# Projection stage prologue: the shift half of the first adaptive modulation moves from VectorE to accumulating TensorE matmuls that read the weight ring

A Trainium2 kernel in raw Bass, reviewed for correctness before it was run.

## The reference

~~~python
import math
import jax, jax.numpy as jnp
from jax import lax
import numpy as np
D_MODEL = 1024
BATCH = 1
SEQ = 2048
DEPTH = 1
HEAD_DIM = 64
MIX_WIDTH = D_MODEL
A_WIDTH = MIX_WIDTH // 4
A_HEADS = A_WIDTH // HEAD_DIM
CHUNK = 128
B_WIDTH = MIX_WIDTH // 2
B_HEADS = B_WIDTH // HEAD_DIM
B_KV_HEADS = B_HEADS // 4
KV_WIDTH = B_KV_HEADS * HEAD_DIM
WINDOW = 128
BLOCK = WINDOW
N_BUCKETS = 32
MAX_DISTANCE = 128
C_WIDTH = MIX_WIDTH - A_WIDTH - B_WIDTH
CONV_WIDTH = 31
IN_WIDTH = 2 * A_WIDTH + B_WIDTH + 2 * KV_WIDTH + 2 * C_WIDTH
N_EXPERTS = 32
N_GROUPS = 4
EXPERTS_PER_GROUP = N_EXPERTS // N_GROUPS
TOP_K = 2
D_EXPERT = D_MODEL // 2
MOE_BLOCK = 128
ALPHA = (2 * DEPTH) ** 0.25
BETA = (8 * DEPTH) ** -0.25
LN_EPS = 1e-5
ADA_SCALE = 0.2
NEG_INF = -1e30
kernel_name = 'hybrid_gmlp_swa_conformer_grouped_moe_encoder'
def _layer_norm(x, g, b):
    xf = x.astype(jnp.float32)
    mu = jnp.mean(xf, axis=-1, keepdims=True)
    var = jnp.mean(jnp.square(xf - mu), axis=-1, keepdims=True)
    return ((xf - mu) * lax.rsqrt(var + LN_EPS)).astype(x.dtype) * g + b
def _t5_bucket(rel):
    nb = N_BUCKETS // 2
    max_exact = nb // 2
    ret = jnp.where(rel > 0, nb, 0)
    n = jnp.abs(rel)
    nf = jnp.maximum(n, 1).astype(jnp.float32)
    large = max_exact + (jnp.log(nf / max_exact) / math.log(MAX_DISTANCE / max_exact)
                         * (nb - max_exact)).astype(jnp.int32)
    large = jnp.minimum(large, nb - 1)
    return ret + jnp.where(n < max_exact, n, large)
def _spatial_gating(z, ln_g, ln_b, ws, bs):
    bsz, seq, _ = z.shape
    u, v = jnp.split(z, 2, axis=-1)
    v = _layer_norm(v, ln_g, ln_b).reshape(bsz, seq // CHUNK, CHUNK, A_HEADS, HEAD_DIM)
    mixed = jnp.einsum('hpq,bnqhd->bnphd', ws, v) + bs.T[None, None, :, :, None]
    return u * mixed.reshape(bsz, seq, A_WIDTH)
def _banded_gqa(q, k, v, sink, rel_bias):
    bsz, seq = q.shape[:2]
    nblk = seq // BLOCK
    grp = B_HEADS // B_KV_HEADS
    qb = q.reshape(bsz, nblk, BLOCK, B_KV_HEADS, grp, HEAD_DIM)
    def band(t):
        tp = jnp.pad(t, ((0, 0), (BLOCK, BLOCK), (0, 0), (0, 0)))
        tp = tp.reshape(bsz, nblk + 2, BLOCK, B_KV_HEADS, HEAD_DIM)
        return jnp.concatenate([tp[:, :-2], tp[:, 1:-1], tp[:, 2:]], axis=2)
    kb, vb = band(k), band(v)
    s = jnp.einsum('bnqkgd,bnskd->bnkgqs', qb, kb,
                   preferred_element_type=jnp.float32) * (HEAD_DIM ** -0.5)
    qi = jnp.arange(BLOCK)
    kj = jnp.arange(3 * BLOCK)
    rel = kj[None, :] - BLOCK - qi[:, None]
    bias = rel_bias.astype(jnp.float32)[_t5_bucket(rel)]
    bias = jnp.transpose(bias, (2, 0, 1)).reshape(B_KV_HEADS, grp, BLOCK, 3 * BLOCK)
    kpos = (jnp.arange(nblk)[:, None] - 1) * BLOCK + kj[None, :]
    valid = (kpos >= 0) & (kpos < seq)
    mask = (jnp.abs(rel) <= WINDOW)[None] & valid[:, None, :]
    s = jnp.where(mask[None, :, None, None], s + bias, NEG_INF)
    sink_col = jnp.broadcast_to(sink.astype(jnp.float32).reshape(B_KV_HEADS, grp, 1, 1),
                                s.shape[:-1] + (1,))
    p = jax.nn.softmax(jnp.concatenate([s, sink_col], axis=-1), axis=-1)[..., :-1]
    o = jnp.einsum('bnkgqs,bnskd->bnqkgd', p.astype(vb.dtype), vb)
    return o.reshape(bsz, seq, B_WIDTH)
def _conformer_conv(z, w_dw, b_dw, ln_g, ln_b):
    a, g = jnp.split(z, 2, axis=-1)
    y = a * jax.nn.sigmoid(g)
    pad = CONV_WIDTH // 2
    y = lax.conv_general_dilated(y, w_dw[:, None, :], window_strides=(1,), padding=[(pad, pad)],
                                 dimension_numbers=('NWC', 'WIO', 'NWC'),
                                 feature_group_count=C_WIDTH) + b_dw
    return jax.nn.silu(_layer_norm(y, ln_g, ln_b))
def _route(h, router_w, router_bias):
    scores = jax.nn.sigmoid(jnp.einsum('td,de->te', h, router_w,
                                       preferred_element_type=jnp.float32))
    sel = (scores + router_bias.astype(jnp.float32)).reshape(-1, N_GROUPS, EXPERTS_PER_GROUP)
    group_score = jnp.sum(lax.top_k(sel, TOP_K)[0], axis=-1)
    g_idx = jnp.argmax(group_score, axis=-1).astype(jnp.int32)
    in_group = jnp.take_along_axis(sel, g_idx[:, None, None], axis=1)[:, 0]
    _, local = lax.top_k(in_group, TOP_K)
    expert = (g_idx[:, None] * EXPERTS_PER_GROUP + local).astype(jnp.int32)
    gates = jnp.take_along_axis(scores, expert, axis=1)
    gates = gates / jnp.sum(gates, axis=-1, keepdims=True)
    return expert, gates
def _moe(h, router_w, router_bias, w_gate, w_up, w_down):
    bsz, seq, d = h.shape
    t = bsz * seq
    hf = h.reshape(t, d)
    expert, gates = _route(hf, router_w, router_bias)
    tk = t * TOP_K
    e_flat = expert.reshape(tk)
    tok_flat = jnp.repeat(jnp.arange(t, dtype=jnp.int32), TOP_K)
    g_flat = gates.reshape(tk)
    order = jnp.argsort(e_flat)
    e_s, tok_s, g_s = e_flat[order], tok_flat[order], g_flat[order]
    counts = jnp.bincount(e_flat, length=N_EXPERTS)
    padded = (counts + MOE_BLOCK - 1) // MOE_BLOCK * MOE_BLOCK
    start = jnp.cumsum(counts) - counts
    pend = jnp.cumsum(padded)
    pstart = pend - padded
    dest = pstart[e_s] + jnp.arange(tk, dtype=jnp.int32) - start[e_s]
    n_blocks = -(-tk // MOE_BLOCK) + N_EXPERTS
    rows = n_blocks * MOE_BLOCK
    buf_tok = jnp.zeros((rows,), jnp.int32).at[dest].set(tok_s)
    buf_g = jnp.zeros((rows,), jnp.float32).at[dest].set(g_s)
    block_expert = jnp.minimum(
        jnp.searchsorted(pend, jnp.arange(n_blocks) * MOE_BLOCK, side='right'),
        N_EXPERTS - 1).astype(jnp.int32)
    xin = hf[buf_tok].reshape(n_blocks, MOE_BLOCK, d)
    def expert_block(args):
        xb, e = args
        return (jax.nn.silu(xb @ w_gate[e]) * (xb @ w_up[e])) @ w_down[e]
    yb = lax.map(expert_block, (xin, block_expert))
    out = jnp.zeros((t, d), h.dtype).at[buf_tok].add(
        yb.reshape(rows, d) * buf_g[:, None].astype(h.dtype))
    return out.reshape(bsz, seq, d)
def setup_inputs(seed: int = 0) -> dict:
    key = jax.random.key(seed)
    ks = iter(jax.random.split(key, 40))
    def nrm(shape, s=1.0):
        return s * jax.random.normal(next(ks), shape, jnp.float32)
    L = DEPTH
    return {
        'x': nrm((BATCH, SEQ, D_MODEL)),
        'c': nrm((BATCH, D_MODEL)),
        'ada_w': nrm((L, D_MODEL, 6 * D_MODEL), ADA_SCALE * D_MODEL ** -0.5),
        'ada_b': nrm((L, 6 * D_MODEL), 0.02),
        'w_in': nrm((L, D_MODEL, IN_WIDTH), D_MODEL ** -0.5),
        'b_in': nrm((L, IN_WIDTH), 0.02),
        'gmlp_ln_g': 1.0 + nrm((L, A_WIDTH), 0.02),
        'gmlp_ln_b': nrm((L, A_WIDTH), 0.02),
        'gmlp_ws': nrm((L, A_HEADS, CHUNK, CHUNK), CHUNK ** -0.5),
        'gmlp_bs': 1.0 + nrm((L, A_HEADS, CHUNK), 0.02),
        'attn_sink': nrm((L, B_HEADS), 0.5),
        'conv_w': nrm((L, CONV_WIDTH, C_WIDTH), CONV_WIDTH ** -0.5),
        'conv_b': nrm((L, C_WIDTH), 0.02),
        'conv_ln_g': 1.0 + nrm((L, C_WIDTH), 0.02),
        'conv_ln_b': nrm((L, C_WIDTH), 0.02),
        'w_out': nrm((L, MIX_WIDTH, D_MODEL), BETA * MIX_WIDTH ** -0.5),
        'b_out': nrm((L, D_MODEL), 0.02),
        'ln_mix_g': 1.0 + nrm((L, D_MODEL), 0.02),
        'ln_mix_b': nrm((L, D_MODEL), 0.02),
        'w_gate': nrm((L, N_EXPERTS, D_MODEL, D_EXPERT), D_MODEL ** -0.5),
        'w_up': nrm((L, N_EXPERTS, D_MODEL, D_EXPERT), D_MODEL ** -0.5),
        'w_down': nrm((L, N_EXPERTS, D_EXPERT, D_MODEL), BETA * D_EXPERT ** -0.5),
        'ln_ffn_g': 1.0 + nrm((L, D_MODEL), 0.02),
        'ln_ffn_b': nrm((L, D_MODEL), 0.02),
        'rel_bias': nrm((N_BUCKETS, B_HEADS), 0.5),
        'router_w': nrm((D_MODEL, N_EXPERTS), D_MODEL ** -0.5),
        'router_bias': nrm((N_EXPERTS,), 0.01),
    }
def reference(x, c, ada_w, ada_b, w_in, b_in, gmlp_ln_g, gmlp_ln_b, gmlp_ws, gmlp_bs,
              attn_sink, conv_w, conv_b, conv_ln_g, conv_ln_b, w_out, b_out,
              ln_mix_g, ln_mix_b, w_gate, w_up, w_down, ln_ffn_g, ln_ffn_b,
              rel_bias, router_w, router_bias):
    bsz, seq, _ = x.shape
    i1 = 2 * A_WIDTH
    i2 = i1 + B_WIDTH
    i3 = i2 + KV_WIDTH
    i4 = i3 + KV_WIDTH
    for l in range(DEPTH):
        mod = jnp.einsum('bd,de->be', jax.nn.silu(c), ada_w[l]) + ada_b[l]
        sh1, sc1, g1, sh2, sc2, g2 = jnp.split(mod[:, None, :], 6, axis=-1)
        h = x * (1.0 + sc1) + sh1
        z = h @ w_in[l] + b_in[l]
        ya = _spatial_gating(jax.nn.gelu(z[..., :i1]), gmlp_ln_g[l], gmlp_ln_b[l],
                             gmlp_ws[l], gmlp_bs[l])
        q = z[..., i1:i2].reshape(bsz, seq, B_HEADS, HEAD_DIM)
        k = z[..., i2:i3].reshape(bsz, seq, B_KV_HEADS, HEAD_DIM)
        v = z[..., i3:i4].reshape(bsz, seq, B_KV_HEADS, HEAD_DIM)
        yb = _banded_gqa(q, k, v, attn_sink[l], rel_bias)
        yc = _conformer_conv(z[..., i4:], conv_w[l], conv_b[l], conv_ln_g[l], conv_ln_b[l])
        y = jnp.concatenate([ya, yb, yc], axis=-1) @ w_out[l] + b_out[l]
        x = _layer_norm(ALPHA * x + (1.0 + g1) * y, ln_mix_g[l], ln_mix_b[l])
        h = x * (1.0 + sc2) + sh2
        y = _moe(h, router_w, router_bias, w_gate[l], w_up[l], w_down[l])
        x = _layer_norm(ALPHA * x + (1.0 + g2) * y, ln_ffn_g[l], ln_ffn_b[l])
    return x
_drawn_inputs = setup_inputs
def setup_inputs(seed=0):
    import zlib
    import numpy as np
    out = dict(_drawn_inputs(seed))
    spreads = {}
    factors = {'gmlp_ln_g': 3.631,
     'gmlp_ln_b': 4.599,
     'gmlp_bs': 3.406,
     'attn_sink': 8.0,
     'conv_ln_g': 3.731,
     'conv_ln_b': 6.593,
     'ln_ffn_g': 2.827,
     'ln_ffn_b': 2.91}
    for name, (base, spread) in spreads.items():
        noise = np.random.default_rng([zlib.crc32(name.encode()), seed]).standard_normal(out[name].shape)
        drawn = base * np.exp(spread * noise) if base else spread * noise
        out[name] = __import__('jax').numpy.asarray(drawn.astype(out[name].dtype))
    for name, factor in factors.items():
        out[name] = (out[name] * factor).astype(out[name].dtype)
    return out
~~~

## The kernel before

This version passed the check below.

Parts that the change does not touch are left out, as marked.

~~~python
import math
from contextlib import ExitStack
import numpy as np
import concourse.bass as bass
from concourse import mybir
ALU = mybir.AluOpType
ACT = mybir.ActivationFunctionType
AX = mybir.AxisListType
F32 = mybir.dt.float32
F32R = mybir.dt.float32r
I32 = mybir.dt.int32
P = 128
D = 1024
SEQ = 2048
TILES = SEQ // P
DC = D // P
HD = 64
A_W, A_HEADS = 256, 4
B_W, B_HEADS, KV_HEADS = 512, 8, 2
C_W, TAPS = 256, 31
HALO = TAPS // 2
CC = C_W // P
IN_W = 2 * A_W + B_W + 2 * KV_HEADS * HD + 2 * C_W
# ... lines 24 to 27 left out
KV_W = KV_HEADS * HD
BAND = 3 * P
N_BUCKETS, MAX_DISTANCE = 32, 128
E, GROUPS, EPG = 32, 4, 8
DE = D // 2
EC = DE // P
ALPHA = 2 ** 0.25
LN_EPS = 1e-5
NEG = -1e30
HALF = 512
BLOCKS_MAX = 64
PIECE = 2
TABLE_ROWS = 6
LIST_COLS = E * TILES
ADA_COLS = 6 * D // P
ADA_PARTS, ADA_RING = 3, 4
N_PARAMS = 7
CONST = {}
# ... lines 46 to 52 left out
CONST_W = _at
def constants():
# ... lines 55 to 64 left out
    put("expert_tie", np.tile((j[None, :] < j[:, None]).reshape(1, -1), (1, GROUPS)))
# ... lines 66 to 102 left out
def wait_apart(engine, met, *waits):
    waits = [(sem, value if isinstance(value, int) else engine.to_reg(value)) for sem, value in waits]
    if any(not isinstance(value, int) for _, value in waits):
        engine.wait_ge(*met)
# ... lines 107 to 110 left out
GATE, VALUE, SGU_V, SGU_U, KEY, VAL, QUERY = range(7)
CHUNK_KINDS = ((GATE, VALUE), (GATE, VALUE), (SGU_V, SGU_V), (SGU_U, SGU_U), (KEY, VAL), (QUERY, QUERY),
               (QUERY, QUERY))
CHUNK_PAIRS = len(CHUNK_KINDS)
CHUNKS = 2 * CHUNK_PAIRS
PER_HALF = 4 * CHUNK_PAIRS
UNITS = 2 * PER_HALF
MACROS = SEQ // HALF
QPAIRS = B_HEADS // 2
EDGE = 32
SPAN = SEQ // 2
CONV_FIRST = (0, SPAN - EDGE // 2)
CONV_COUNT = (SPAN - EDGE // 2, SPAN + EDGE // 2)
LN_WINDOWS = (((0, 512), (512, 496)), ((0, 352), (352, 344), (696, 344)))
LN_BANKS = (7, 4, 5)
TAPS_AT = {4: 3, 5: 3, 6: 3, 7: 3, 8: 4, 9: 4, 10: 2, 11: 3, 12: 1, 13: 2, 14: 3, 15: 2, 16: 4, 17: 4, 18: 3, 19: 4,
           20: 3, 21: 4, 22: 4, 23: 3}
ADA_AT = 2
WO_AT = 17
WO_ROWS = DC + 1
# ... lines 131 to 138 left out
EMPTIED_BY_ACT = (GATE, SGU_V, SGU_U, VAL)
EMPTIED_BY_DVE = (VALUE, KEY, QUERY)
def project_tokens(nc, io, keep):
    with ExitStack() as ctx:
        def sb(name, shape, dt=F32):
            return ctx.enter_context(nc.sbuf_tensor(name, shape, dt))
        def sem(name):
            keep["done_semaphores"].append(nc.alloc_semaphore(name=name))
            return keep["done_semaphores"][-1]
        const = keep["const"]
        C = {k: const[:, a:b] for k, (a, b) in CONST.items()}
# ... lines 150 to 167 left out
        v_stat = sb("v_stat", [P, 4, 6])
        v_mean = sb("v_mean", [P, 4, 2])
        v_var, v_rstd = sb("v_var", [P, 4]), sb("v_rstd", [P, 4])
        ada_c, ada_sig, ada_silu = sb("ada_c", [P, DC]), sb("ada_sig", [P, DC]), sb("ada_silu", [P, DC])
        ada_b = sb("ada_b_sb", [P, 2 * DC])
        ada_b_rows = sb("ada_b_rows", [P, 2, HALF])
        mod, mod1 = sb("mod", [P, 2 * DC]), sb("mod1", [P, 2 * DC])
        mod_rows = sb("mod_rows", [P, 2, HALF])
        b_in = sb("b_in_cols", [P, CHUNKS])
        g_ws = sb("g_ws", [P, A_HEADS, P])
        g_bs = sb("g_bs_rows", [P, A_HEADS, P])
        g_gain = sb("g_gain", [P, 2])
        g_shift = sb("g_shift", [P, A_W])
        g_bias = sb("g_bias", [P, 2, P])
        cw = sb("cw", [P, CC, TAPS + 3])
        relb = sb("relb", [N_BUCKETS + 1, B_HEADS])
        onehot = v_nat[0:N_BUCKETS + 1, 0:2, :].rearrange("p a b -> p (a b)")
        toe = v_nat[0:B_HEADS, 2:4, :].rearrange("p a b -> p (a b)")
        ada_sum = [gelu_v[:, :, :].rearrange("p a b -> p (a b)"), gelu_u[:, :, :].rearrange("p a b -> p (a b)")]
        ada_ring = [q_stage[:, :, :, :].rearrange("p a b c -> p (a b c)"),
                    cat_stage[:, :, :, :].rearrange("p a b c -> p (a b c)"),
                    y_win[:, :, :].rearrange("p a b -> p (a b)")[:, 0:2 * D],
                    conv[:, :, :].rearrange("p a b -> p (a b)")[:, 0:2 * D]]
        wo_stage = [x[:, :, :].rearrange("p a b -> p (a b)") for x in (gelu_v, v_nat)]
        wo_stage_hi = gelu_u[:, :, :].rearrange("p a b -> p (a b)")
        gain1 = tmp[:, :, :].rearrange("p a b -> p (a b)")
        ada_late = [x_raw[:, 4 * i:4 * i + 4, :].rearrange("p a b -> p (a b)") for i in range(2)]
        banks = [ctx.enter_context(nc.psum_tensor(f"proj_bank{b}", [P, HALF], F32)) for b in range(8)]
        V_BANKS, MIX_BANKS, VAL_BANK, ADA_BANK = (3, 4), (5, 6), 3, 7
        consts_landed, params_landed = sem("consts_landed"), sem("params_landed")
        ada_landed = [sem(f"ada_landed_{i}") for i in range(ADA_RING)]
        ada_used, ada_summed, mod_ready, mod1_ready = (
            sem("ada_used"), sem("ada_summed"), sem("mod_ready"), sem("mod1_ready"))
        ada_sig_ready, ada_silu_ready = sem("ada_sig_ready"), sem("ada_silu_ready")
        late_landed = [sem(f"ada_late_landed_{i}") for i in range(2)]
        late_used, rows_read, rows_ready, rows_stored = (
            sem("late_used"), sem("rows_read"), sem("rows_ready"), sem("rows_stored"))
        toe_filled, toe_ready, toe_stored, toe_spread = (
            sem("toe_filled"), sem("toe_ready"), sem("toe_stored"), sem("toe_spread"))
        gain_landed, wo_scaled, wo_high, wo_low, wo_hi_stored = (
            sem("gain_landed"), sem("wo_scaled"), sem("wo_high"), sem("wo_low"), sem("wo_hi_stored"))
        wo_landed = [sem(f"wo_raw_landed_{i}") for i in range(2)]
        wo_lo_stored = [sem(f"wo_lo_stored_{i}") for i in range(2)]
        bias_filled, bias_ready = sem("bias_filled"), sem("bias_ready")
        x_landed = [sem(f"x_landed_{i}") for i in range(4)]
        x_mod_act, x_mod_dve, x_high, x_low = sem("x_mod_act"), sem("x_mod_dve"), sem("x_high"), sem("x_low")
        w_landed = [sem(f"w_landed_{i}") for i in range(2)]
        w_high, w_low = sem("w_high"), sem("w_low")
        filled, act_emptied, dve_emptied, kq_high = (
            sem("proj_filled"), sem("act_emptied"), sem("dve_emptied"), sem("kq_high"))
        q_stored = [sem(f"q_stored_{i}") for i in range(2)]
# ... lines 219 to 237 left out
        N_STAGED = ya_index(3, 1) + 1
# ... lines 239 to 241 left out
            return (h, p + 1) if p + 1 < CHUNK_PAIRS else (h + 1, 0)
        def y_source(h, c, tap):
            first = EDGE + CONV_FIRST[h] - SPAN * h - HALO + tap
            return y_win[:, c, first:first + CONV_COUNT[h]]
        def conv_cols(h, w):
            a, n = LN_WINDOWS[h][w]
            return slice(a, a + n)
        block = ctx.enter_context(nc.Block())
        @block.sync
        def _(sp):
            sp.dma_start(ada_c[:, :], io["c"]).then_inc(consts_landed, 16)
            sp.dma_start(const[:, :], io["const"]).then_inc(consts_landed, 16)
            sp.dma_start(ada_b[:, :], io["ada_b"]).then_inc(consts_landed, 16)
            sp.dma_start(relb[:, :], io["relb"]).then_inc(consts_landed, 16)
            sp.dma_start(onehot, io["onehot"]).then_inc(consts_landed, 16)
            for k in range(DC):
                if k >= ADA_RING:
                    sp.wait_ge(ada_used, k - ADA_RING + 1)
                sp.dma_start(ada_ring[k % ADA_RING], io["ada_w"][k]).then_inc(ada_landed[k % ADA_RING], 16)
            def load_w(h, p, side):
                c = chunk_of(h, p, side)
                if c >= 2:
                    sp.wait_ge(w_low, c - 1)
                sp.dma_start(w_raw[side][:, :, :].rearrange("p a b -> p (a b)"), io["w_in"][2 * p + side]
                             ).then_inc(w_landed[side], 16)
            def load_x(macro, piece):
                sp.dma_start(x_raw[:, 2 * piece:2 * piece + 2, :].rearrange("p a b -> p (a b)"),
                             io["xT"][macro, :, 2 * HALF * piece:2 * HALF * (piece + 1)]
                             ).then_inc(x_landed[piece], 16)
            def load_late(i):
                if i < 2:
                    sp.wait_ge(x_low, DC + 4 * (i + 1))
                else:
                    sp.wait_ge(late_used, i - 1)
                sp.dma_start(ada_late[i % 2], io["ada_w"][DC + i]).then_inc(late_landed[i % 2], 16)
            def store_cat(index, dst):
                sp.wait_ge(cat_low, index + 1)
# ... lines 279 to 297 left out
            def store_q(n):
# ... lines 299 to 301 left out
                for hl in range(2):
                    sp.dma_start(io["q"][8 * h + 4 * m:8 * h + 4 * m + 4, :, 2 * (p - 5) + side, hl, :].rearrange(
                        "t p n -> p t n"), q_stage[:, at % 2, hl, :].rearrange("p (t c) -> p t c", c=P)
                        ).then_inc(q_stored[at % 2], 16)
            load_w(0, 0, 0)
            load_w(0, 0, 1)
# ... lines 308 to 363 left out
            for slot in range(2):
                sp.wait_ge(cat_stored[slot], 16 * N_STAGED)
                sp.wait_ge(q_stored[slot], 16 * units_up_to(UNITS - 1, (QUERY,)))
            sp.wait_ge(yc_stored, 16 * len(late_cat))
            sp.wait_ge(rows_stored, 32)
        @block.tensor
        def _(pe):
            mm, tr = nc.tensor.matmul, nc.tensor.transpose
            pe.wait_ge(consts_landed, 16 * 5)
            mm(banks[4][0:B_HEADS, :], relb[:, :], onehot, start=True, stop=True).then_inc(toe_filled, 1)
            pe.wait_ge(params_landed, 16 * N_PARAMS)
            for c in range(2):
                for hh in range(2):
                    rows, head = slice(HD * hh, HD * hh + HD), 2 * c + hh
                    out = banks[5][rows, c * P:(c + 1) * P]
                    mm(out, g_shift[:, head * HD:(head + 1) * HD], g_ws[:, head, :], start=True, stop=False)
                    last = mm(out, ident[:, 0:1].to_broadcast([P, HD]), g_bs[:, head, :], start=False, stop=True)
            last.then_inc(bias_filled, 1)
            pe.wait_ge(ada_used, DC)
            for at in range(2 * DC):
                last = mm(banks[6][:, at:at + 1], ada_sum[at // DC][:, (at % DC) * P:(at % DC + 1) * P],
                          C["ones"][:, 0:1], start=True, stop=True)
            last.then_inc(ada_summed, 1)
            def project(n):
                h, p, m, side = unit_of(n)
                macro, bank = 2 * h + m, banks[n % 3]
                if n >= 3:
                    if kind_of(n - 3) in EMPTIED_BY_ACT:
                        pe.wait_ge(act_emptied, units_up_to(n - 3, EMPTIED_BY_ACT))
                    else:
                        pe.wait_ge(dve_emptied, units_up_to(n - 3, EMPTIED_BY_DVE))
                pe.wait_ge(w_low, chunk_of(h, p, side) + 1)
                for k in range(DC):
                    if p == 0 and side == 0:
                        pe.wait_ge(x_low, DC * macro + k + 1)
                    mm(bank[:, :], w_hi[side][:, k, :], x_hi[m][:, k, :], start=(k == 0), stop=False)
                    mm(bank[:, :], w_hi[side][:, k, :], x_lo[m][:, k, :], start=False, stop=False)
                    last = mm(bank[:, :], w_lo[side][:, k, :], x_hi[m][:, k, :], start=False, stop=(k == DC - 1))
                last.then_inc(filled, 1)
            def sum_late(i):
                part, k = divmod(i, DC)
                pe.wait_ge(late_landed[i % 2], 16 * (i // 2 + 1))
                if i == 0:
                    pe.wait_ge(ada_silu_ready, 1)
                if i == DC:
                    pe.wait_ge(rows_read, 1)
# ... lines 410 to 427 left out
            def mix(macro):
# ... lines 429 to 431 left out
                else:
                    pe.wait_ge(bias_ready, 1)
                    pe.wait_ge(mod_ready, 1)
                for c in range(2):
                    for i in range(4):
# ... lines 437 to 490 left out
                    conv_var(h)
        @block.vector
        def _(dve):
            tt, ts, stt, copy = (nc.vector.tensor_tensor, nc.vector.tensor_scalar, nc.vector.scalar_tensor_tensor,
                                 nc.vector.tensor_copy)
            steps = Count()
            steps.begin(0)
            def after():
                dve.wait_ge(dve_steps, steps.now())
            def low(out, raw, high):
                return tt(out, raw, high, ALU.subtract)
            dve.wait_ge(ada_sig_ready, 1)
            tt(ada_silu[:, :], ada_c[:, :], ada_sig[:, :], ALU.mult).then_inc(ada_silu_ready, 1)
            dve.wait_ge(ada_silu_ready, 1)
            for k in range(DC):
                dve.wait_ge(ada_landed[k % ADA_RING], 16 * (k // ADA_RING + 1))
                if k > 0:
                    dve.wait_ge(ada_used, k)
                for half in range(2):
                    piece = ada_ring[k % ADA_RING][:, half * D:(half + 1) * D]
                    if k == 0:
                        last = ts(ada_sum[half], piece, ada_silu[:, 0:1], None, ALU.mult)
                    else:
                        last = stt(ada_sum[half], piece, ada_silu[:, k:k + 1], ada_sum[half], ALU.mult, ALU.add)
                last.then_inc(ada_used, 1)
            nc.vector.memset(y_win[:, :, 0:EDGE], 0.0).then_inc(dve_steps, steps.one())
            nc.vector.memset(y_win[:, :, EDGE + SPAN:], 0.0).then_inc(dve_steps, steps.one())
            nc.vector.memset(carry[:, :], 0.0).then_inc(dve_steps, steps.one())
            dve.wait_ge(ada_summed, 1)
            tt(mod[:, :], banks[6][:, 0:2 * DC], ada_b[:, :], ALU.add).then_inc(mod_ready, 1)
            dve.wait_ge(mod_ready, 1)
            ts(mod1[:, :], mod[:, :], 1.0, None, ALU.add).then_inc(mod1_ready, 1)
            dve.wait_ge(mod1_ready, 1)
            def split_w(h, p, side):
                c = chunk_of(h, p, side)
                dve.wait_ge(w_high, c + 1)
                low(w_lo[side][:, :, :], w_raw[side][:, :, :], w_hi[side][:, :, :].bitcast(F32)).then_inc(w_low, 1)
            def modulate(macro, k):
                dve.wait_ge(x_landed[k // 2], 16 * (macro + 1))
                ts(x_raw[:, k, :], x_raw[:, k, :], mod1[:, DC + k:DC + k + 1], mod[:, k:k + 1], ALU.mult, ALU.add
                   ).then_inc(x_mod_dve, 1)
            def split_x(macro, k):
                dve.wait_ge(x_high, DC * macro + k + 1)
                low(x_lo[macro % 2][:, k, :], x_raw[:, k, :], x_hi[macro % 2][:, k, :].bitcast(F32)
                    ).then_inc(x_low, 1)
            def first_x(macro):
                for k in range(1, DC, 2):
                    modulate(macro, k)
                    split_x(macro, k - 1)
                    split_x(macro, k)
# ... lines 541 to 543 left out
            dve.wait_ge(bias_filled, 1)
            copy(g_bias[:, :, :].rearrange("p a b -> p (a b)"), banks[5][:, 0:2 * P]).then_inc(bias_ready, 1)
            first_x(1)
            dve.wait_ge(params_landed, 16 * N_PARAMS)
# ... lines 548 to 562 left out
            def normalise_sgu(macro):
# ... lines 564 to 572 left out
                after()
                ts(v_var[:, :], v_mean[:, :, 1], LN_EPS, None, ALU.add).then_inc(v_eps_ready, 1)
            def finish_sgu(macro):
                dve.wait_ge(v_rstd_ready, macro + 1)
# ... lines 577 to 587 left out
            def gate_sgu(macro):
# ... lines 589 to 595 left out
                for c in range(2):
                    dve.wait_ge(mix_emptied, 2 * macro + c + 1)
                    tt(gelu_u[:, c, :], tmp[:, c, :], gelu_u[:, c, :], ALU.mult).then_inc(ya_ready, 1)
                for c in range(2):
                    index = ya_index(macro, c)
# ... lines 601 to 603 left out
            def centre(h):
                for w in range(len(LN_WINDOWS[h])):
                    n, at = LN_WINDOWS[h][w][1], windows_before(h, w)
                    dve.wait_ge(mean_filled, at + 1)
                    tt(conv[:, :, conv_cols(h, w)], conv[:, :, conv_cols(h, w)],
                       banks[LN_BANKS[w]][:, 0:n].unsqueeze(1).to_broadcast([P, CC, n]), ALU.subtract
                       ).then_inc(cen_ready, 1)
            def invert(h):
                for w in range(len(LN_WINDOWS[h])):
                    n, at = LN_WINDOWS[h][w][1], windows_before(h, w)
                    cols = conv_cols(h, w)
                    dve.wait_ge(std_ready, at + 1)
                    nc.vector.reciprocal(std[:, cols], std[:, cols]).then_inc(dve_steps, steps.one())
                    after()
# ... lines 618 to 634 left out
            for h in range(2):
                taps = convolve(h)
                for r in range(PER_HALF):
# ... lines 638 to 645 left out
                    if kind == VALUE:
                        if h == 1 and p == 0 and m == 0:
                            dve.wait_ge(var_filled, len(LN_WINDOWS[0]))
                            copy(y_win[:, :, 0:EDGE], y_win[:, :, SPAN:SPAN + EDGE]).then_inc(dve_steps, steps.one())
                            after()
                        dve.wait_ge(filled, n + 1)
# ... lines 652 to 717 left out
        def _(act):
# ... lines 719 to 728 left out
            act.wait_ge(toe_filled, 1)
            nc.scalar.mul(toe, banks[4][0:B_HEADS, :], HD ** 0.5).then_inc(toe_ready, 1)
            def split_w(h, p, side):
                c = chunk_of(h, p, side)
                act.wait_ge(w_landed[side], 16 * (c // 2 + 1))
                if c >= 2:
                    act.wait_ge(filled, PER_HALF * (c - 2 >= CHUNKS) + 4 * ((c - 2) % CHUNKS // 2) + 2 + side + 1)
                nc.scalar.copy(w_hi[side][:, :, :], w_raw[side][:, :, :]).then_inc(w_high, 1)
            def modulate(macro, k):
                act.wait_ge(x_landed[k // 2], 16 * (macro + 1))
                af(x_raw[:, k, :], x_raw[:, k, :], ACT.Identity, bias=mod[:, k:k + 1],
                   scale=mod1[:, DC + k:DC + k + 1]).then_inc(x_mod_act, 1)
            def split_x(macro, k):
                nc.scalar.copy(x_hi[macro % 2][:, k, :], x_raw[:, k, :]).then_inc(x_high, 1)
            def first_x(macro):
                for k in range(0, DC, 2):
# ... lines 745 to 750 left out
            split_w(0, 0, 1)
            act.wait_ge(mod1_ready, 1)
            first_x(0)
            first_x(1)
            act.wait_ge(params_landed, 16 * N_PARAMS)
            BEFORE_X2 = DC
            def keep_val(macro):
                act.wait_ge(val_filled, macro + 1)
                nc.scalar.copy(v_all[:, 4 * macro:4 * macro + 4, :].rearrange("p a b -> p (a b)"),
                               banks[VAL_BANK][:, :]).then_inc(val_emptied, 1)
            def high_ya(macro):
                for c in range(2):
                    index = ya_index(macro, c)
                    act.wait_ge(ya_ready, 2 * macro + c + 1)
                    if index >= 2:
                        act.wait_ge(cat_stored[index % 2], 32 * (index // 2))
                    nc.scalar.copy(cat_stage[:, index % 2, 0, :].bitcast(F32R), gelu_u[:, c, :]).then_inc(cat_high, 1)
            def square(h):
                for w in range(len(LN_WINDOWS[h])):
# ... lines 770 to 776 left out
            def silu(h):
                for w in range(len(LN_WINDOWS[h])):
                    cols, n = conv_cols(h, w), LN_WINDOWS[h][w][1]
                    at = windows_before(h, w)
                    act.wait_ge(norm_ready, at + 1)
                    for c in range(CC):
                        last = af(conv[:, c, cols], conv[:, c, cols], ACT.Silu, bias=cw[:, c, TAPS + 2:TAPS + 3],
                                  scale=cw[:, c, TAPS + 1:TAPS + 2])
                    last.then_inc(silu_ready, 1)
                    act.wait_ge(silu_ready, at + 1)
                    for c in range(CC):
                        index = yc_index(h, w, c)
# ... lines 789 to 791 left out
            def late_silu(w):
                cols, n, at = conv_cols(1, w), LN_WINDOWS[1][w][1], windows_before(1, w)
                act.wait_ge(norm_ready, at + 1)
                for c in range(CC):
                    last = af(conv[:, c, cols], conv[:, c, cols], ACT.Silu, bias=cw[:, c, TAPS + 2:TAPS + 3],
# ... lines 797 to 801 left out
                else:
                    act.wait_ge(vT_filled, MACROS)
                    act.wait_ge(cat_low, N_STAGED)
                    act.wait_ge(dve_emptied, units_up_to(PER_HALF + 7, EMPTIED_BY_DVE))
                act.wait_ge(silu_ready, at + 1)
                for c in range(CC):
                    nc.scalar.copy(late_cat[CC * w + c][:, 0, 0:n].bitcast(F32R), conv[:, c, cols]
                                   ).then_inc(late_cat_high, 1)
            for n in range(UNITS):
# ... lines 811 to 819 left out
                if kind == GATE:
                    if n >= 4:
                        act.wait_ge(dve_emptied, units_up_to(n - 3 if p == 1 else n - PER_HALF + 5, EMPTIED_BY_DVE))
                    act.wait_ge(filled, n + 1)
                    af(sig[:, m, :], bank[:, :], ACT.Sigmoid, bias=bias).then_inc(act_emptied, 1)
                elif kind == SGU_V:
# ... lines 826 to 830 left out
                    act.wait_ge(filled, n + 1)
                    af(gelu_v[:, side, :], bank[:, :], ACT.Gelu_apprx_tanh, bias=bias).then_inc(act_emptied, 1)
                elif kind == SGU_U:
                    if macro > 0:
                        act.wait_ge(cat_low, ya_index(macro - 1, side) + 1)
                    act.wait_ge(filled, n + 1)
                    af(gelu_u[:, side, :], bank[:, :], ACT.Gelu_apprx_tanh, bias=bias).then_inc(act_emptied, 1)
                elif kind == KEY:
                    act.wait_ge(filled, n + 1)
# ... lines 840 to 846 left out
                elif kind == QUERY:
                    at = units_up_to(n, (QUERY,)) - 1
                    if at >= 2:
                        act.wait_ge(q_stored[at % 2], 32 * (at // 2))
                    act.wait_ge(filled, n + 1)
                    af(q_stage[:, at % 2, 0, :].bitcast(F32R), bank[:, :], ACT.Identity, bias=bias
# ... lines 853 to 915 left out
def attend_tokens(nc, io, keep):
    with ExitStack() as ctx:
        def sb(name, shape, dt=F32):
            return ctx.enter_context(nc.sbuf_tensor(name, shape, dt))
        def sem(name):
            return ctx.enter_context(nc.semaphore(name))
        const = keep["const"]
        C = {k: const[:, a:b] for k, (a, b) in CONST.items()}
# ... lines 924 to 961 left out
        S = [ctx.enter_context(nc.psum_tensor(f"psum_scores{g}", [P, HALF], F32)) for g in range(2)]
        W = [ctx.enter_context(nc.psum_tensor(f"psum_wo{g}", [P, HALF], F32)) for g in range(2)]
        T = [ctx.enter_context(nc.psum_tensor(f"psum_pT{g}", [P, HALF], F32)) for g in range(2)]
        O = ctx.enter_context(nc.psum_tensor("psum_o", [P, HALF], F32))
        M = ctx.enter_context(nc.psum_tensor("psum_misc", [P, HALF], F32))
# ... lines 967 to 997 left out
        STEPS = TILES + 7
# ... lines 999 to 1059 left out
        def _(pe):
# ... lines 1061 to 1145 left out
            def fold_logits(t):
                pe.wait_ge(parts_ready, t + 1)
                mm(M[:, 0:E], logit_parts[:, :], C["fold"], start=True, stop=True).then_inc(logits_filled, 1)
            def positions(u):
                pe.wait_ge(router_ready, u + 1)
# ... lines 1151 to 1156 left out
                mm(both.rearrange("p (i e) -> p i e", i=2), C["ones"],
                   carry[:, :].unsqueeze(1).to_broadcast([P, 2, E]), start=False, stop=True).then_inc(pos_filled, 1)
            for s in range(STEPS):
                z, attn, out, route_of = (tile_at(s, lag) for lag in (0, 1, 2, 3))
# ... lines 1161 to 1180 left out
        def _(dve):
# ... lines 1182 to 1187 left out
            dve.wait_ge(band_landed, 32)
            ts(sink8[:, :], sink[:, :], HD ** 0.5, None, ALU.mult).then_inc(setup_steps, 1)
            dve.wait_ge(setup_steps, 1)
            nc.vector.memset(route[:, :, :], 0.0).then_inc(setup_steps, 1)
# ... lines 1192 to 1222 left out
            def residual(t):
# ... lines 1224 to 1227 left out
                for half in range(2):
                    cols = slice(half * HALF, (half + 1) * HALF)
                    dve.wait_ge(wo_filled, 2 * t + half + 1)
                    tt(r[:, cols], x_tile[:, t % 2, cols], W[half][:, :], ALU.add).then_inc(r_ready, 1)
                for half in range(2):
                    cols = slice(half * HALF, (half + 1) * HALF)
                    dve.wait_ge(r_ready, 2 * t + half + 1)
                    last = nc.vector.bn_stats(r_stat[:, 6 * half:6 * half + 6], r[:, cols])
                last.then_inc(out_steps, out_n.one())
                dve.wait_ge(out_steps, out_n.now())
                nc.vector.bn_aggr(r_stat[:, 12:14], r_stat[:, 0:12]).then_inc(out_steps, out_n.one())
                dve.wait_ge(out_steps, out_n.now())
                ts(r_stat[:, 14:15], r_stat[:, 13:14], LN_EPS, None, ALU.add).then_inc(eps_ready, 1)
                out_n.end()
            def low_yb(t):
# ... lines 1243 to 1266 left out
            def place(u):
# ... lines 1268 to 1280 left out
                tt(starts[:, :, :, :], C["tile_starts"].unsqueeze(1).unsqueeze(1).to_broadcast([P, 2, 2, n_starts]),
                   places.unsqueeze(3).to_broadcast([P, 2, 2, n_starts]), ALU.is_le).then_inc(pos_steps, pos_n.one())
                ts(row[:, :, :], experts, float(TILES), None, ALU.mult).then_inc(pos_steps, pos_n.one())
                dve.wait_ge(pos_steps, pos_n.now())
                nc.vector.tensor_reduce(n_before[:, :, :], starts[:, :, :, :], AX.X, ALU.add
# ... lines 1286 to 1296 left out
            def router(u):
# ... lines 1298 to 1303 left out
                if u > 0:
                    dve.wait_ge(route_kept, u)
                    dve.wait_ge(carry_ready, u)
                ts(sc[:, u % 2, :, :], sc[:, u % 2, :, :], 1.0, None, ALU.add).then_inc(router_steps, n.one())
                yield after()
                nc.vector.reciprocal(sc[:, u % 2, :, :], sc[:, u % 2, :, :]).then_inc(router_steps, n.one())
# ... lines 1310 to 1329 left out
                yield after()
                ts(top2[:, :], rank[:, :], 1.5, None, ALU.is_lt).then_inc(router_steps, n.one())
                yield after()
                tt(gates[:, :, :].rearrange("p t e -> p (t e)"), sel[:, :, :].rearrange("p t e -> p (t e)"), top2[:, :],
# ... lines 1334 to 1355 left out
                yield after()
                ts(won[:, :], won[:, :], 0.5, None, ALU.is_lt).then_inc(router_steps, n.one())
                yield after()
                tt(mask[:, :, :].rearrange("p t (g i) -> p (t g) i", g=GROUPS),
# ... lines 1360 to 1375 left out
                tt(chosen[:, :, 1, :], C["e_plus_1"].unsqueeze(1).to_broadcast([P, 2, E]),
                   best[:, :, 1:2].to_broadcast([P, 2, E]), ALU.is_equal).then_inc(router_steps, n.one())
                ts(route[:, :, 0], best[:, :, 0], -1.0, float(E), ALU.mult, ALU.add).then_inc(router_steps, n.one())
                ts(route[:, :, 3], best[:, :, 1], -1.0, None, ALU.add).then_inc(router_steps, n.one())
                yield after()
                tt(at_place[:, :, :, :], chosen[:, :, :, :], gates[:, :, :].unsqueeze(2).to_broadcast([P, 2, 2, E]),
# ... lines 1382 to 1393 left out
            for s in range(STEPS):
# ... lines 1395 to 1420 left out
                if s == 2:
# ... lines 1422 to 1427 left out
                    for norm_row in (x1_gain, x1_shift):
                        ts(norm_row[:, :], norm_row[:, :], ALPHA, None, ALU.mult).then_inc(setup_steps, 1)
                advance(parts, 2 if pair_at(s, 5) is not None else 40)
            dve.wait_ge(route_kept, TILES // 2)
        @block.scalar
        def _(act):
# ... lines 1434 to 1459 left out
            for s in range(STEPS):
# ... lines 1461 to 1479 left out
                if route_of is not None:
                    act.wait_ge(parts_filled, route_of + 1)
                    if route_of > 0:
                        act.wait_ge(logits_filled, route_of)
                    nc.scalar.copy(logit_parts[:, :], M[:, 2 * P:3 * P]).then_inc(parts_ready, 1)
                if attn is not None:
                    act.wait_ge(o_filled, attn + 1)
# ... lines 1487 to 1544 left out
def expert_tiles(nc):
    with ExitStack() as ctx:
        def sb(name, shape, dt=F32):
            return ctx.enter_context(nc.sbuf_tensor(name, shape, dt))
# ... lines 1549 to 1559 left out
def run_experts(nc, io, keep):
    with ExitStack() as ctx:
        def sb(name, shape, dt=F32):
            return ctx.enter_context(nc.sbuf_tensor(name, shape, dt))
        def sem(name):
            return ctx.enter_context(nc.semaphore(name))
        const = keep["const"]
        C = {k: const[:, a:b] for k, (a, b) in CONST.items()}
        ident = C["identity"]
        NJ = BLOCKS_MAX + 2
# ... lines 1570 to 1587 left out
        G, U = (ctx.enter_context(nc.psum_tensor(n, [P, DE], F32)) for n in ("psum_gate", "psum_up"))
        X = [ctx.enter_context(nc.psum_tensor(f"psum_x{i}", [P, HALF], F32)) for i in range(2)]
        Y = [ctx.enter_context(nc.psum_tensor(f"psum_y{i}", [P, HALF], F32)) for i in range(2)]
        H = ctx.enter_context(nc.psum_tensor("psum_h", [P, HALF], F32))
        N = ctx.enter_context(nc.psum_tensor("psum_counts", [P, HALF], F32))
# ... lines 1593 to 1701 left out
        def _(pe):
            mm, tr = nc.tensor.matmul, nc.tensor.transpose
            mm(N[0:E, 0:1], keep["carry"][:, :], C["ones"][:, 0:1], start=True, stop=True).then_inc(counted, 1)
            pe.wait_ge(n_blocks_ready, 1)
            for i in range(2):
# ... lines 1707 to 1719 left out
            def gate_up(j, e):
# ... lines 1721 to 1723 left out
                for k in range(DC):
# ... lines 1725 to 1731 left out
                    mm(G[:, :], x_lo[:, k, :], gu_hi[:, k, gate], start=False, stop=final)
                    mm(U[:, :], x_lo[:, k, :], gu_hi[:, k, up], start=False, stop=final).then_inc(gu_chunk_done, 1)
            def down(j, e):
                pe.wait_ge(h_low_ready, j + 1)
# ... lines 1736 to 1776 left out
        def _(act):
            af = nc.scalar.activation
            def split_gate_up(e, slot, j):
                for k in range(DC):
                    if k % PIECE == 0:
                        act.wait_ge(gu_landed[k // PIECE], 16 * (e + 1))
                    if j is not None:
                        act.wait_ge(gu_chunk_done, DC * j + (k + 1))
                    nc.scalar.copy(gu_hi[:, k, :], raw_chunk(slot, k)).then_inc(gu_high_ready, 1)
            def split_down(e, j):
                for c in range(EC):
                    if c % PIECE == 0:
                        act.wait_ge(down_landed[c // PIECE], 16 * (e + 1))
                    if j is not None:
                        act.wait_ge(down_chunk_done, EC * j + (c + 1))
                    nc.scalar.copy(down_hi[:, c, :], down_raw[:, c, :]).then_inc(down_high_ready, 1)
            def split_x(j):
                act.wait_ge(x_transposed, j + 1)
# ... lines 1795 to 1800 left out
            def split_hidden(j):
                act.wait_ge(h_transposed, j + 1)
                nc.scalar.copy(h_hi[:, :, :].rearrange("p a b -> p (a b)"), H[:, :]).then_inc(h_high_ready, 1)
            def add_up(t):
                act.wait_ge(late_landed[t], 16)
# ... lines 1806 to 1861 left out
        def _(dve):
# ... lines 1863 to 1869 left out
            dve.wait_ge(counted, 1)
            copy(counts[:, :], N[0:E, 0:1]).then_inc(table_steps, made.one())
            after()
            ts(over[:, :], C["tile_starts"][0:E, :], counts[:, 0:1], None, ALU.is_lt).then_inc(table_steps, made.one())
# ... lines 1874 to 1985 left out
def build(nc, io):
    with ExitStack() as ctx:
        keep = {
            name: ctx.enter_context(nc.sbuf_tensor(name, shape, dt))
# ... lines 1990 to 1994 left out
        keep["gate_up_landed"] = [ctx.enter_context(nc.semaphore(f"gate_up_landed_{piece}"))
                                  for piece in range(DC // PIECE)]
        keep["down_landed"] = [ctx.enter_context(nc.semaphore(f"down_landed_{piece}"))
                               for piece in range(EC // PIECE)]
        with ExitStack() as mixing:
            keep["k_all"] = mixing.enter_context(nc.sbuf_tensor("k_all", [P, 2, SEQ], F32R))
            keep["v_all"] = mixing.enter_context(nc.sbuf_tensor("v_all", [P, TILES, KV_W], F32))
            keep["x_raw"] = mixing.enter_context(nc.sbuf_tensor("x_raw", [P, DC, HALF], F32))
            keep["q_tile"] = mixing.enter_context(nc.sbuf_tensor("q_tile", [P, 2, QPAIRS, 2, P], F32R))
            keep["band_landed"] = mixing.enter_context(nc.semaphore("band_landed"))
            keep["q_landed"] = [mixing.enter_context(nc.semaphore(f"q_landed_{i}")) for i in range(2)]
# ... lines 2006 to 2008 left out
def kernel(**inputs):
# ... lines 2010 to 2063 left out
    io = {k: nc.dram_tensor(f"in_{k}", v.shape, mybir.dt.from_np(v.dtype), kind="ExternalInput").ap()
          for k, v in arrays.items()}
    io["out"] = nc.dram_tensor("out", (TILES, P, D), F32, kind="ExternalOutput").ap()
    io["toe"] = nc.dram_tensor("toe_rows", (B_HEADS, P, 4 * P), F32, kind="Internal")
    io["x1"] = nc.dram_tensor("x1_kept", (TILES + 1, P, D), F32, kind="Internal").ap()
    io["h2"] = nc.dram_tensor("h2_kept", (TILES + 1, P, D), F32, kind="Internal").ap()
    io["toe_row"] = nc.dram_tensor("toe_row_kept", (B_HEADS, 4 * P), F32, kind="Internal").ap()
    io["wo"] = nc.dram_tensor("w_out_kept", (WO_ROWS, P, 2, D), F32, kind="Internal").ap()
    io["mods"] = nc.dram_tensor("mod_rows_kept", (4, D), F32, kind="Internal").ap()
    io["q"] = nc.dram_tensor("q_kept", (TILES, P, QPAIRS, 2, P), F32, kind="Internal").ap()
    io["ya"] = nc.dram_tensor("ya_kept", (TILES, P, 2, 2, P), F32, kind="Internal").ap()
    io["yc"] = nc.dram_tensor("yc_kept", (P, CC, 2, SEQ), F32, kind="Internal").ap()
    io["h2_rows"] = io["h2"].rearrange("t p d -> (t p) d")
    io["x1_rows"] = io["x1"].rearrange("t p d -> (t p) d")
    lists = nc.dram_tensor("expert_lists", (P * LIST_COLS, 2), I32, kind="Internal").ap()
# ... lines 2079 to 2084 left out
~~~

## The change

The first 2·D modulation columns used to be built entirely on VectorE, as a running weighted sum over eight ring chunks, and then folded across partitions by a ones matmul. This version lets TensorE take the shift half straight from each ring chunk with `ada_silu[:, k:k+1]` as the moving operand, so VectorE handles only the scale half. The bias enters PSUM bank 6 through an identity matmul that opens the accumulation. `mod` and `mod1` are then both read directly from that bank. A new semaphore, `ada_shift_used`, tells the loader when TensorE has finished with a ring slot.

~~~diff
--- before.py
+++ after.py
@@ -182,9 +182,9 @@
         cw = sb("cw", [P, CC, TAPS + 3])
         relb = sb("relb", [N_BUCKETS + 1, B_HEADS])
         onehot = v_nat[0:N_BUCKETS + 1, 0:2, :].rearrange("p a b -> p (a b)")
         toe = v_nat[0:B_HEADS, 2:4, :].rearrange("p a b -> p (a b)")
-        ada_sum = [gelu_v[:, :, :].rearrange("p a b -> p (a b)"), gelu_u[:, :, :].rearrange("p a b -> p (a b)")]
+        ada_sum = gelu_v[:, :, :].rearrange("p a b -> p (a b)")
         ada_ring = [q_stage[:, :, :, :].rearrange("p a b c -> p (a b c)"),
                     cat_stage[:, :, :, :].rearrange("p a b c -> p (a b c)"),
                     y_win[:, :, :].rearrange("p a b -> p (a b)")[:, 0:2 * D],
                     conv[:, :, :].rearrange("p a b -> p (a b)")[:, 0:2 * D]]
@@ -195,10 +195,10 @@
         banks = [ctx.enter_context(nc.psum_tensor(f"proj_bank{b}", [P, HALF], F32)) for b in range(8)]
         V_BANKS, MIX_BANKS, VAL_BANK, ADA_BANK = (3, 4), (5, 6), 3, 7
         consts_landed, params_landed = sem("consts_landed"), sem("params_landed")
         ada_landed = [sem(f"ada_landed_{i}") for i in range(ADA_RING)]
-        ada_used, ada_summed, mod_ready, mod1_ready = (
-            sem("ada_used"), sem("ada_summed"), sem("mod_ready"), sem("mod1_ready"))
+        ada_used, ada_shift_used, ada_summed, mod_ready, mod1_ready = (
+            sem("ada_used"), sem("ada_shift_used"), sem("ada_summed"), sem("mod_ready"), sem("mod1_ready"))
         ada_sig_ready, ada_silu_ready = sem("ada_sig_ready"), sem("ada_silu_ready")
         late_landed = [sem(f"ada_late_landed_{i}") for i in range(2)]
         late_used, rows_read, rows_ready, rows_stored = (
             sem("late_used"), sem("rows_read"), sem("rows_ready"), sem("rows_stored"))
@@ -256,8 +256,9 @@
             sp.dma_start(onehot, io["onehot"]).then_inc(consts_landed, 16)
             for k in range(DC):
                 if k >= ADA_RING:
                     sp.wait_ge(ada_used, k - ADA_RING + 1)
+                    sp.wait_ge(ada_shift_used, k - ADA_RING + 1)
                 sp.dma_start(ada_ring[k % ADA_RING], io["ada_w"][k]).then_inc(ada_landed[k % ADA_RING], 16)
             def load_w(h, p, side):
                 c = chunk_of(h, p, side)
                 if c >= 2:
@@ -378,12 +379,20 @@
                     out = banks[5][rows, c * P:(c + 1) * P]
                     mm(out, g_shift[:, head * HD:(head + 1) * HD], g_ws[:, head, :], start=True, stop=False)
                     last = mm(out, ident[:, 0:1].to_broadcast([P, HD]), g_bs[:, head, :], start=False, stop=True)
             last.then_inc(bias_filled, 1)
+            mm(banks[6][:, 0:2 * DC], ident, ada_b[:, :], start=True, stop=False)
+            pe.wait_ge(ada_silu_ready, 1)
+            for k in range(DC):
+                pe.wait_ge(ada_landed[k % ADA_RING], 16 * (k // ADA_RING + 1))
+                for at in range(DC):
+                    last = mm(banks[6][:, at:at + 1], ada_ring[k % ADA_RING][:, at * P:(at + 1) * P],
+                              ada_silu[:, k:k + 1], start=False, stop=False)
+                last.then_inc(ada_shift_used, 1)
             pe.wait_ge(ada_used, DC)
-            for at in range(2 * DC):
-                last = mm(banks[6][:, at:at + 1], ada_sum[at // DC][:, (at % DC) * P:(at % DC + 1) * P],
-                          C["ones"][:, 0:1], start=True, stop=True)
+            for at in range(DC):
+                last = mm(banks[6][:, DC + at:DC + at + 1], ada_sum[:, at * P:(at + 1) * P], C["ones"][:, 0:1],
+                          start=False, stop=(at == DC - 1))
             last.then_inc(ada_summed, 1)
             def project(n):
                 h, p, m, side = unit_of(n)
                 macro, bank = 2 * h + m, banks[n % 3]
@@ -505,22 +514,20 @@
             for k in range(DC):
                 dve.wait_ge(ada_landed[k % ADA_RING], 16 * (k // ADA_RING + 1))
                 if k > 0:
                     dve.wait_ge(ada_used, k)
-                for half in range(2):
-                    piece = ada_ring[k % ADA_RING][:, half * D:(half + 1) * D]
-                    if k == 0:
-                        last = ts(ada_sum[half], piece, ada_silu[:, 0:1], None, ALU.mult)
-                    else:
-                        last = stt(ada_sum[half], piece, ada_silu[:, k:k + 1], ada_sum[half], ALU.mult, ALU.add)
-                last.then_inc(ada_used, 1)
+                piece = ada_ring[k % ADA_RING][:, D:2 * D]
+                if k == 0:
+                    ts(ada_sum, piece, ada_silu[:, 0:1], None, ALU.mult).then_inc(ada_used, 1)
+                else:
+                    stt(ada_sum, piece, ada_silu[:, k:k + 1], ada_sum, ALU.mult, ALU.add).then_inc(ada_used, 1)
             nc.vector.memset(y_win[:, :, 0:EDGE], 0.0).then_inc(dve_steps, steps.one())
             nc.vector.memset(y_win[:, :, EDGE + SPAN:], 0.0).then_inc(dve_steps, steps.one())
             nc.vector.memset(carry[:, :], 0.0).then_inc(dve_steps, steps.one())
             dve.wait_ge(ada_summed, 1)
-            tt(mod[:, :], banks[6][:, 0:2 * DC], ada_b[:, :], ALU.add).then_inc(mod_ready, 1)
+            copy(mod[:, :], banks[6][:, 0:2 * DC]).then_inc(mod_ready, 1)
+            ts(mod1[:, :], banks[6][:, 0:2 * DC], 1.0, None, ALU.add).then_inc(mod1_ready, 1)
             dve.wait_ge(mod_ready, 1)
-            ts(mod1[:, :], mod[:, :], 1.0, None, ALU.add).then_inc(mod1_ready, 1)
             dve.wait_ge(mod1_ready, 1)
             def split_w(h, p, side):
                 c = chunk_of(h, p, side)
                 dve.wait_ge(w_high, c + 1)
~~~

## The check

The check is the build for the chip, then a run in the instruction-level simulator with its race detector on. The run must end, and the outputs must be finite and agree with the reference within bounds. The ways it can end:

A. it passes
B. a data race: two accesses to the same memory (SBUF, PSUM or DRAM) that nothing orders, a PSUM bank conflict among them
C. a semaphore race: a wait that different increments can meet, or an increment or clear that is not ordered with a wait and can change what the wait sees
D. deadlock or hang: instructions wait on each other for ever, whether the build finds the cycle, the simulator stops, or the run times out
E. NaN or inf turns up in an output or on the way
F. wrong values: finite, but they differ from the reference by more than the check allows
G. a read of memory that was never written or still holds another tile's data, or an access out of bounds
H. the build refuses the kernel: no space, an operand or instruction that the hardware rules do not allow, or a check of the builder such as low-precision accumulation
I. the chip stops the program with an error

## The review, before the run

**Ring slots and their second reader.** Each slot of `ada_ring` now has two readers. VectorE reads columns D:2D and TensorE reads columns 0:D.

The DMA refill is guarded for both. For k ≥ 4, SP waits for `ada_used` and `ada_shift_used` to reach k−3. Each reader increments once per chunk, in order, so chunk k−4 is finished on both engines.

The slots are also aliases of other buffers. `ada_ring[2]` is `y_win` flattened, columns 0:2D. Right after its own loop, VectorE runs `nc.vector.memset(y_win[:, :, 0:EDGE], 0.0)`. For c = 0 that writes flat columns 0:32 of slot 2. TensorE reads those columns at k = 2 and k = 6, with `at = 0`, through `ada_ring[k % ADA_RING][:, at * P:(at + 1) * P]`.

What orders TensorE's k = 6 read before the memset?
- VectorE's last relevant wait is at k = 7: `ada_landed[3]` ≥ 32 and `ada_used` ≥ 7.
- The k = 7 DMA was issued after `ada_shift_used` ≥ 4, which covers TensorE only through k = 3.
- `ada_used` is VectorE's own counter.
- `dve.wait_ge(ada_summed, 1)`, which would cover TensorE's whole loop, comes after the three memsets.

So nothing orders the read and the write. Before the change VectorE was the only compute reader of the slot, and its own `ada_used` wait at k = 7 protected the memset. In practice TensorE probably finishes k = 6 first, so values may come out right, but a happens-before detector still sees an unordered read and write. This is the least trustworthy place.

The other memset, from `EDGE + SPAN`, lands for c = 0 in the scale half, which only VectorE reads. The c = 1 part of the first memset does too, taking a row of about 1088. The later users of `q_stage`, `cat_stage` and `conv` come after the modulation is ready, hence after `ada_summed`.

**Deadlock.** TensorE reaches the new loop only after `pe.wait_ge(params_landed, 16 * N_PARAMS)`. SP now stops at k = 4 until TensorE has consumed chunk 0. If the seven parameter loads are issued by SP after its ring loop, this is a cycle. Those loads are not shown. TensorE's bias matmuls were placed ahead of the ada wait, which suggests the parameters land early from another queue. This stays open.

**PSUM bank 6.** The identity matmul with `start=True` writes columns 0:16 and sets their bits. Every later matmul has `start=False`, so each one adds; the Trainium skill's PSUM page states this add-where-set rule. No other `start=True` touches bank 6 before the read. Only column 15 gets `stop=True`; that page says the last flag has no hardware effect, leaving a small risk of a simulator check.

**Bank 6 readers.** `mod1` now reads bank 6 after `mod_ready` has fired, while `mix` waits on `mod_ready`. TensorE must first pass `x_low`, which VectorE raises only after `dve.wait_ge(mod1_ready, 1)`, so the order holds.

**ScalarE reading `mod`.** It waits only on `mod1_ready`, whose instruction follows the copy on the same engine. The earlier passing code relied on the same in-order completion with `last.then_inc(ada_used, 1)` covering two writes.

**Operands.** `ada_silu` is guarded by `pe.wait_ge(ada_silu_ready, 1)`. `ada_b` and the identity are covered by `consts_landed` ≥ 80. The contraction gives Σₚ w[p, at·128+m]·silu[p, k], which matches the old sum. The scale columns land at DC + at as before. `ada_sum` is read after `ada_used` ≥ DC. All operands are fp32, so only the rounding order changes.

Chances: A 0.06, B 0.76, C 0.01, D 0.12, E 0.01, F 0.01, G 0.01, H 0.02, I 0.00.

Forecast: B

## The result

The version failed with a data race.

~~~text
RaceCondition: Single-core race (core 0)
WRITE(y_win) without proper synchronization with prior op READ(y_win) which is PE instruction #59, but this WRITE is only synchronized with PE instructions through #42.
Prior Instruction I-376 :  PE Matmult wait:S[ada_landed_2]>=32 out=[dt.float32@proj_bank6_set:[[512, 128], [1, 1]]] in=[dt.float32@ada_silu_set+6:[[8, 128], [1, 1]], dt.float32@y_win_set:[[2144, 128], [1, 128]]] start_tensor_calc=False stop_tensor_calc=False tile_size=(128, 128) tile_position=(0, 0) 
Current Instruction I-2172 : DVE Memset out=[dt.float32@y_win_set:[[2144, 128], [1072, 2], [1, 32]]] mode=Const constant=0  update:S[dve_steps]++1
~~~

## The repair

A later version passed the same check. Against the failing version:

~~~diff
--- before.py
+++ after.py
@@ -514,18 +514,19 @@
             for k in range(DC):
                 dve.wait_ge(ada_landed[k % ADA_RING], 16 * (k // ADA_RING + 1))
                 if k > 0:
                     dve.wait_ge(ada_used, k)
                 piece = ada_ring[k % ADA_RING][:, D:2 * D]
                 if k == 0:
                     ts(ada_sum, piece, ada_silu[:, 0:1], None, ALU.mult).then_inc(ada_used, 1)
                 else:
                     stt(ada_sum, piece, ada_silu[:, k:k + 1], ada_sum, ALU.mult, ALU.add).then_inc(ada_used, 1)
+            dve.wait_ge(ada_shift_used, DC)
             nc.vector.memset(y_win[:, :, 0:EDGE], 0.0).then_inc(dve_steps, steps.one())
             nc.vector.memset(y_win[:, :, EDGE + SPAN:], 0.0).then_inc(dve_steps, steps.one())
             nc.vector.memset(carry[:, :], 0.0).then_inc(dve_steps, steps.one())
             dve.wait_ge(ada_summed, 1)
             copy(mod[:, :], banks[6][:, 0:2 * DC]).then_inc(mod_ready, 1)
             ts(mod1[:, :], banks[6][:, 0:2 * DC], 1.0, None, ALU.add).then_inc(mod1_ready, 1)
             dve.wait_ge(mod_ready, 1)
             dve.wait_ge(mod1_ready, 1)
             def split_w(h, p, side):
~~~

## Why

**The fault.** `ada_ring[2]` is not storage of its own. It is `y_win[:, :, :].rearrange("p a b -> p (a b)")[:, 0:2 * D]`, so ring chunks k = 2 and k = 6 sit in `y_win`. The change gave each ring slot a second reader, TensorE, through `ada_ring[k % ADA_RING][:, at * P:(at + 1) * P]`. It guarded the refill of the slot against that reader with `sp.wait_ge(ada_shift_used, k - ADA_RING + 1)`. It did not guard the next use of the same bytes, VectorE's `nc.vector.memset(y_win[:, :, 0:EDGE], 0.0)`.

**The overlap.** The message gives `y_win` a row of 1072 elements. The memset writes flat columns 0:32 (c = 0) and 1072:1104 (c = 1). TensorE reads flat columns 0:1024 of the slot, so only the c = 0 part meets its reads. The second memset writes 1056:1072 for c = 0, inside the scale half that only VectorE reads, and for c = 1 it starts at 2128, past the slot's 2048 columns.

**Which read.** The prior instruction waits for `ada_landed_2` at 32, which is `16 * (6 // 4 + 1)`. It uses `ada_silu` column 6 and starts at offset 0 of `y_win`. It is therefore k = 6, `at` = 0.

**The counts #59 and #42.** Counting TensorE's matmuls from 1:
- The `toe` matmul is #1.
- The `g_bias` loop makes eight, #2 to #9.
- The identity matmul that loads `ada_b` is #10.
- Chunk k then takes eight, starting at 11 + 8k. Chunk 3 is #35 to #42 and chunk 6 begins at #59.

VectorE's last wait before the memset that says anything about TensorE is the one on `ada_landed[3]` at k = 7. SP issued that DMA only after `ada_shift_used` reached 7 − 4 + 1 = 4, and the fourth increment sits on #42. So VectorE knows of TensorE through #42 and writes over a read at #59. `dve.wait_ge(ada_summed, 1)`, which would cover all of TensorE's loop, comes after the three memsets.

Before the change the ring's only compute reader was VectorE. Its read of chunk 6 was covered by its own `ada_used` wait at k = 7, so the memsets needed nothing from TensorE.

**The repair.** One line is added before the memsets: `dve.wait_ge(ada_shift_used, DC)`. The eighth increment is on the last matmul of k = 7, and TensorE completes matmuls in program order, so every ring read precedes the memset. This is a real ordering edge and cures the race. A value of 7 would already cover `y_win`, since k = 7 is in `conv`; that is not run. The wait does not cycle, as the passing run shows: VectorE has by then issued all eight `ada_used` increments, and TensorE's shift loop as printed needs nothing later from VectorE.

Moving the memsets below the existing `ada_summed` wait should order them too. That is not run.

The printed repair contains no other change. Its pass also shows that the accumulation in bank 6, the split of `mod` and `mod1`, and the `params_landed` wait in front of TensorE's loop are accepted as they stand.

**Not settled.** The message names the read as the prior operation and the memset as the current one. It gives no times, and it does not say whether any value was damaged.

## On a chip

It could do harm, depending on timing. The Trainium skill's architecture overview says engines run in parallel and that unsynchronised access to the same memory is a real hazard; if VectorE ran ahead, zeros would replace columns 0:32 of weight chunk 6 and the first 32 shift values would lose that chunk's contribution. No chip run is shown, so whether TensorE ever lags that far is open.

## The review in hindsight

The review was right on both the letter and the place. The deciding step was to resolve `ada_ring[2]` to `y_win` and then ask what covers TensorE's k = 6 read before the memset. Working out that the k = 7 DMA implies only `ada_shift_used` ≥ 4, hence TensorE "only through k = 3", predicts the tool's #42 exactly.

Two small flaws remain. The row of `y_win` was put at "about 1088", while the message shows 1072; the conclusion that the c = 1 part falls in the scale half holds either way. The remark that TensorE "probably finishes k = 6 first" had no support in the code. The code allows TensorE to be as far back as the start of chunk 4 when VectorE reaches the memset.

The deadlock suspicion over `params_landed` was fairly left open, since the lines that load the parameters are not printed. The repaired version keeps that wait in the same place and passes, which closes it.

## What to carry to other kernels

When a change gives a buffer a reader on another engine, check every later writer of those bytes, under all of the buffer's aliases, and not only the DMA that refills it. A ring's refill wait proves the reader done with chunks up to one ring length back and no further, so after the loop the last chunks are still unproven. Before the storage is used again, wait for the new reader's full count. Work out the flat offsets of each alias to see which writes really overlap.
